# A change to a kernel

A Trainium2 kernel in raw Bass. Each change is traced through the code before it is run; then its result is given, and at the end why.

## The inputs

From the reference program:

~~~python
D_MODEL = 2048
BATCH = 1
SEQ = 256
DEPTH = 1
DEC_BATCH = 8
DEC_SEQ = 1
PAST_LEN = 2048
PAGE_SIZE = 128
MIX_WIDTH = D_MODEL
GLA_WIDTH = MIX_WIDTH // 2
RWKV_WIDTH = MIX_WIDTH - GLA_WIDTH
GLA_HEADS = 4
GLA_DV = GLA_WIDTH // GLA_HEADS
GLA_DK = GLA_DV // 2
GLA_KEY_WIDTH = GLA_HEADS * GLA_DK
GLA_GATE_RANK = 16
GLA_GATE_NORMALIZER = 16.0
GLA_CHUNK = 64
RWKV_HEAD = 64
RWKV_HEADS = RWKV_WIDTH // RWKV_HEAD
RWKV_W_RANK = 64
RWKV_A_RANK = 64
RWKV_G_RANK = 128
GLA_SPLITS = (GLA_KEY_WIDTH, GLA_KEY_WIDTH, GLA_WIDTH, GLA_GATE_RANK, GLA_WIDTH)
RWKV_SPLITS = (RWKV_WIDTH, RWKV_W_RANK, RWKV_WIDTH, RWKV_WIDTH, RWKV_A_RANK, RWKV_G_RANK)
GLA_COLS = sum(GLA_SPLITS)
RWKV_COLS = sum(RWKV_SPLITS)
IN_COLS = GLA_COLS + RWKV_COLS
N_GROUPS = 4
EXPERTS_PER_GROUP = 8
TOP_K_IN_GROUP = 2
EXPERT_FF = 512
NORM_EPS = 1e-6
GLA_NORM_EPS = 1e-5
RWKV_GN_EPS = 64e-5
kernel_name = 'hymba_gla_rwkv7_hmoe_adaln'
~~~

The reference program's inputs, by name, type and shape:

~~~text
x_prompt: float32 [1, 256, 2048]
x_sample: float32 [8, 1, 2048]
state_gla: float32 [1, 8, 4, 128, 256]
state_rwkv: float32 [1, 8, 16, 64, 64]
state_shift: float32 [1, 8, 3328]
c_prompt: float32 [1, 2048]
c_sample: float32 [8, 2048]
w_ada: float32 [1, 2048, 12288]
b_ada: float32 [1, 12288]
norm_mix: float32 [1, 2048]
norm_ffn: float32 [1, 2048]
w_in: float32 [1, 2048, 6416]
gla_gate_w2: float32 [1, 16, 512]
gla_gate_b: float32 [1, 512]
gla_norm: float32 [1, 256]
rwkv_mu: float32 [1, 3328]
rwkv_w0: float32 [1, 1024]
rwkv_w2: float32 [1, 64, 1024]
rwkv_a0: float32 [1, 1024]
rwkv_a2: float32 [1, 64, 1024]
rwkv_g2: float32 [1, 128, 1024]
rwkv_k_k: float32 [1, 1024]
rwkv_k_a: float32 [1, 1024]
rwkv_r_k: float32 [1, 16, 64]
rwkv_gn_w: float32 [1, 1024]
rwkv_gn_b: float32 [1, 1024]
w_out: float32 [1, 2048, 2048]
w_router_group: float32 [1, 2048, 4]
w_router_expert: float32 [1, 2048, 32]
w_exp_gate: float32 [1, 4, 8, 2048, 512]
w_exp_up: float32 [1, 4, 8, 2048, 512]
w_exp_down: float32 [1, 4, 8, 512, 2048]
norm_final: float32 [2048]
w_ada_final: float32 [2048, 4096]
b_ada_final: float32 [4096]
~~~

## The kernel

This version passes the check below. Parts that the changes do not touch are left out, as marked.

~~~python
from contextlib import ExitStack
import numpy as np
import concourse.bass as bass
from concourse import mybir
F32 = mybir.dt.float32
F32R = mybir.dt.float32r
I32 = mybir.dt.int32
ALU = mybir.AluOpType
ACT = mybir.ActivationFunctionType
AX = mybir.AxisListType
P = 128
D = 2048
# ... lines 13 to 19 left out
BANK = 512
# ... lines 21 to 24 left out
CH = 64
NCH = NP_ // CH
RCOLS = 3328
GCOLS = 3088
NG, NE, FF = 4, 8, 512
NEXP = NG * NE
# ... lines 31 to 45 left out
def hymba_layer(nc, x_prompt, x_sample, state_gla, state_rwkv, state_shift, c_prompt, c_sample,
# ... lines 47 to 51 left out
    ctx = ExitStack()
    with ctx:
        sems = {}
        def S(name):
            if name not in sems:
                sems[name] = ctx.enter_context(nc.semaphore(name))
            return sems[name]
# ... lines 59 to 76 left out
        def sb(name, cols, rows=P, dt=F32):
            return ctx.enter_context(nc.sbuf_tensor(name, [rows, cols], dt))
        sizes = (("ring", (MOE_SLOTS - 1) * RING + KD * NT), ("ht", KD * NT), ("g2", 1024), ("pj", NTILE * NT))
        with ExitStack() as parts:
            ring_r, ht_r, g2_r, pj_r = (parts.enter_context(nc.sbuf_tensor(f"{name}_parts", [P, cols], F32R))
# ... lines 82 to 86 left out
        xt = xt_flat[:].rearrange("p (k n) -> p k n", n=NT)
        ht = ht_flat[:].rearrange("p (k n) -> p k n", n=NT)
        pj = pj_flat[:].rearrange("p (k n) -> p k n", n=NT)
        mod = sb("mod", 8 * KD * COND)[:].rearrange("p (s k n) -> p s k n", s=8, n=COND)
        vecs = sb("vecs", V_END)
        ident = sb("ident", P)
        ones = sb("ones", P)
        bones = sb("bones", P)
        ct = sb("ct", KD * CPAD)[:].rearrange("p (k n) -> p k n", n=CPAD)
        lm = sb("lm", 8 * P)[:].rearrange("p (l n) -> p l n", n=P)
        mstrict = sb("mstrict", P)
        gla_at = sb("gla_at", 7)
        om_mu = sb("om_mu", 26)
        gw2, kz = g2[0:GATE_RANK, 0:512], g2[0:NS, :].rearrange("p (b d) -> p b d", d=GLA_DK)
        misc = sb("misc", 1040)
        head_at = sb("head_at", 30)
        om_ka = sb("om_ka", 8)
        ada_row = sb("ada_row", BANK)
        rstd = sb("rstd", NT)[:]
        tmp_s = sb("tmp_s", NS)[:]
        gscale = sb("gscale", KD * COND)[:].rearrange("p (k n) -> p k n", n=COND)
# ... lines 108 to 114 stand in the diff
        w_hi = ring_r[:, MIX_SLOTS * RING:(MIX_SLOTS + 1) * RING].rearrange("p (m k c) -> p m k c", m=2, c=P)
        ht_hi = ring_r[:, (MOE_SLOTS - 1) * RING:].rearrange("p (k n) -> p k n", n=NT)
        ht_lo = ht_r[:].rearrange("p (k n) -> p k n", n=NT)
        gl_w = g2[:, 512:768].rearrange("p (k c) -> p k c", c=GATE_RANK)
        gl_lo, gl_hi = (g2_r[:, at:at + 256].rearrange("p (k c) -> p k c", c=GATE_RANK) for at in (512, 768))
        shift_row = pj_flat[0:NS, 1280:1280 + RCOLS]
        vec_rows = pj_flat[:, 0:3 * P].rearrange("p (g c) -> p g c", c=P)
        idx_f = pj_flat[:, 512:640].bitcast(I32)
        idx_p = pj_flat[:, 640:768].bitcast(I32)
        idx_x = pj_flat[:, 768:896].bitcast(I32)
        xor_f = pj_flat[:, 896:1024]
        tri_f = pj_flat[:, 1024:1152]
        ge_f = pj_flat[:, 1152:1280]
        s3 = ring[:, 3 * RING:4 * RING]
        shift_out = ta[0:COND, 4864:4864 + RCOLS]
        cum = xt_flat[:, 0:1024]
        cum4 = cum.rearrange("p (h n) -> p h n", n=NP_)
        e_flat = xt_flat[:, 1024:2048]
        z4 = xt_flat[:, 1024:2080].rearrange("p (h n) -> p h n", n=NT)
        at0 = xt_flat[:, 2080:3104].rearrange("p (h n) -> p h n", n=NP_)
        at1 = xt_flat[:, 3104:3616].rearrange("p (h n) -> p h n", n=P)
# ... lines 136 to 155 left out
        rr, rk, rv = pj[:, TR:TR + 8, :], pj[:, TK7:TK7 + 8, :], pj[:, TV7:TV7 + 8, :]
# ... lines 157 to 160 left out
        y8 = ht[:, 8:16, :]
        W_RT = [(k, pj_flat[:, (TWA if k < 7 else TGL) * NT + k % 7 * 36:(TWA if k < 7 else TGL) * NT + (k % 7 + 1) * 36])
                for k in range(14)] + [(k, rstd[:, (k - 14) * 36:(k - 13) * 36]) for k in (14, 15)]
        w_rt = [at for _, at in W_RT]
# ... lines 165 to 167 left out
        sh_turned = xt_flat[:, 0:BANK]
        lt, mk = (ta[:, i * 1024:(i + 1) * 1024].rearrange("p (j a n) -> p j a n", a=2, n=CH) for i in range(2))
        ttm = ta[:, 2048:3072].rearrange("p (f a j n) -> p f a j n", f=2, a=2, n=CH)
        lo = [ta[:, 3072 + i * 512:3584 + i * 512].rearrange("p (j n) -> p j n", n=CH) for i in range(2)]
        st, v_t, b_t, k_t = (s3[:, i * 512:(i + 1) * 512].rearrange("p (j n) -> p j n", n=CH) for i in range(4))
        pm, um, sa = (ta[:, 6208 + i * 512:6720 + i * 512].rearrange("p (j n) -> p j n", n=CH) for i in range(3))
        cmask, ceye = lm[:, :, 0:CH], lm[:, 7, 0:CH]
        mboth, mturn = lm[:, 0:2, CH:P], lm[:, 2, CH:P]
# ... lines 176 to 179 left out
        sr_new = pm
# ... lines 181 to 184 left out
        at = [0]
        def room(cols):
            at[0] += cols
            return pj_flat[:, at[0] - cols:at[0]]
# ... lines 189 to 193 left out
        pick, le, oh_1, oh_2 = (room(3 * NE).rearrange("p (c e) -> p c e", e=NE) for _ in range(4))
        g_exp, oh_g = (room(3 * NG).rearrange("p (c g) -> p c g", g=NG) for _ in range(2))
        top_g, top_1, top_2, least, e2, w_1, w_2 = (room(3) for _ in range(7))
# ... lines 197 to 199 left out
        sg_at = at[0]
# ... lines 201 to 205 left out
        y_hi, y_lo = (pj_r[:, at[0] + i * D:at[0] + (i + 1) * D] for i in range(2))
# ... lines 207 to 211 left out
        assert at[0] + 2 * D <= NTILE * NT
# ... lines 213 to 217 left out
        eight = misc[:, 384:392]
# ... lines 219 to 259 left out
        block = ctx.enter_context(nc.Block())
# ... lines 261 to 283 left out
        GROUPS = [slice(c * CH, (c + 1) * CH) for c in range(NCH)] + [slice(NP_, NT)]
# ... lines 285 to 291 left out
        def y_end(b):
            if b < 8:
                cols = slice((b // 2) * BANK, (b // 2 + 1) * BANK)
# ... lines 295 to 303 left out
        def _(sp):
# ... lines 305 to 316 left out
            def in_load(u, parts):
# ... lines 318 to 322 left out
                for at, col, width in parts:
                    sp.dma_start(w[:, :, at:at + width], w_in[0, :, col:col + width].rearrange("(k p) c -> p k c", p=P))\
# ... lines 325 to 350 left out
            def ada_load2(weights, sec, at, peeled=0, pieces=range(PIECES)):
                for i in pieces:
# ... lines 353 to 358 left out
                    src = weights[:, bass.ds(at * D, D)].rearrange("(k p) c -> p k c", p=P)
# ... lines 360 to 363 left out
            for tile, part, col, width in SHIFT_PARTS:
                at = tile * P + part
                sp.dma_start(ss_prompt[0, :, col:col + width], shift_out[0:1, at:at + width]).then_inc(S("ss_out"), 16)
                sp.dma_start(ss_sample[0, :, col:col + width], shift_out[1:COND, at:at + width])\
# ... lines 368 to 420 left out
            for b in (0, 1, 2, 3, 4, 5, 6, 7):
# ... lines 422 to 425 left out
                cols = slice((b // 2) * BANK, (b // 2 + 1) * BANK)
# ... lines 427 to 432 left out
        def _(pool):
# ... lines 434 to 445 left out
            for h in range(2):
                r = slice(RD * h, RD * h + RD)
# ... lines 448 to 451 left out
            for tile, part, col, width in SHIFT_PARTS:
                at = tile * P + part
                pool.dma_start(shift_row[:, at:at + width], state_shift[0, :, col:col + width])\
# ... lines 455 to 474 left out
            def masks_apart():
                mlink = Chain(pool, "consts", N_CONSTS)
                mlink(pool.tensor_copy(lm[CH:P, :, 0:CH], lm[CH:P, :, CH:P]))
                for h in range(2):
                    r = slice(CH * h, CH * h + CH)
                    for a, op in enumerate((ALU.is_gt, ALU.is_ge)):
                        mlink(pool.affine_select(out=lm[r, a, CH:P], in_=ones[r, 0:CH], compare_op=op, fill=0.0, base=0,
                                                 pattern=[[1, CH]], channel_multiplier=-1))
                mlink(pool.memset(mturn, 0.0))
                odd = ceye.rearrange("p (m a) -> p m a", a=2)[:, :, 1:2]
# ... lines 485 to 502 left out
            for first, last in ((0, 7), (7, 14), (14, 16)):
                at = (pj_flat[:, TWA * NT:TWA * NT + 252], pj_flat[:, TGL * NT:TGL * NT + 252], rstd[:, 0:72])[first // 7]
                at = at.rearrange("p (k c) -> p k c", c=NG + NEXP)
                rows = slice(first * P, last * P)
                pool.dma_start(at[:, :, 0:NG], w_router_group[0, rows].rearrange("(k p) c -> p k c", p=P))\
                    .then_inc(S("rt_in"), 16)
                pool.dma_start(at[:, :, NG:NG + NEXP], w_router_expert[0, rows].rearrange("(k p) c -> p k c", p=P))\
# ... lines 510 to 531 left out
            for n in range(RD // SI):
                rows = slice(n * SI, (n + 1) * SI)
# ... lines 534 to 559 left out
            for h in range(2):
                r = slice(RD * h, RD * h + RD)
# ... lines 562 to 575 left out
            rlink(pool.iota(eight, pattern=[[1, NE]], base=0, channel_multiplier=0, allow_small_or_imprecise_dtypes=True))
# ... lines 577 to 594 left out
            for i, b in enumerate(END_ACT):
                pool.wait_ge(S("yo_a"), i + 1)
                dst, row, _ = y_end(b)
                pool.tensor_tensor(dst, dst, row, ALU.add).then_inc(S("yo_p"), 1)
        @block.scalar
        def _(act):
# ... lines 601 to 611 left out
            for g, group in enumerate(rows):
                at = 0
                for v in group:
                    if isinstance(v, tuple):
                        v, c = v
                        act.dma_start(vec_rows[at:at + 1, g, c:c + RD], v.rearrange("(r c) -> r c", c=RD))\
                            .then_inc(S("vec_in"), 16)
                        at += c // RD
                    else:
                        n = v.shape[0] // P
                        act.dma_start(vec_rows[at:at + n, g, :], v.rearrange("(r c) -> r c", c=P))\
                            .then_inc(S("vec_in"), 16)
                        at += n
# ... lines 625 to 632 left out
            def ada(sec):
# ... lines 634 to 638 left out
                act.copy(early_row if sec in (2, 3) else ada_row[:], pb[7][:]).then_inc(S("ada_evac"), 1)
            for k in range(KD):
                act.wait_ge(S("xT_ps"), k + 1)
                act.copy(xt[:, k, :], pb[2 + k % 4][:, 0:NT]).then_inc(S("xT_evac"), 1)
# ... lines 643 to 652 left out
            def hi(q):
                act.copy(ht_hi[:, 4 * q:4 * q + 4, :], ht[:, 4 * q:4 * q + 4, :]).then_inc(S("h_hi"), 1)
            def weight_hi(t):
# ... lines 656 to 659 left out
                act.copy(w_hi[:, t % 2], weight_tile(ring, in_slot(t), t % 2)).then_inc(S("w_hi"), 1)
            def evac(t):
                act.wait_ge(S("in_ps"), t + 1)
                src, d = pb[t % 2][:, 0:NT], IN_DEST[t]
                if t >= GLA_TILES:
                    act.activation(pj[:, d, :], src, ACT.Identity, scale=om_mu[:, d - TR:d - TR + 1])
                    act.copy(so_raw[:, d - TR, :], src[:, NP_ - 1:NT]).then_inc(S("ev_a"), 1)
# ... lines 667 to 691 left out
            act.copy(gl_hi, gl_w).then_inc(once("gl_hi")[0], 1)
# ... lines 693 to 725 left out
            def v_out(i):
                act.wait_ge(S("vt_ps"), i + 1)
                act.copy(v_tok[:, i // 2, (i % 2) * BANK:(i % 2 + 1) * BANK], pb[6][:]).then_inc(S("vt_evac"), 1)
# ... lines 729 to 744 left out
            for b in range(2):
                last = act.copy(v_row[:, b * BANK:(b + 1) * BANK], pb[6 + b][0:NS, :])
# ... lines 747 to 750 left out
            for c in range(TC):
                last = act.copy(kd_tok[:, c, :], pb[6 + c][:])
# ... lines 753 to 755 left out
            act.copy(k_row, pb[2][0:NS, :]).then_inc(once("ks_evac")[0], 1)
            def o_out(b):
                act.wait_ge(S("go_ps"), b + 1)
                act.copy(o_gla[:, 2 * b:2 * b + 2, 0:NP_], pb[GO_BANKS[b]][:].rearrange("p (t n) -> p t n", n=NP_))\
# ... lines 760 to 769 left out
            for i in range(2):
                last = act.copy(sg_new[:, 2 * i:2 * i + 2, :], pb[6 + i][:].rearrange("p (h e) -> p h e", e=GLA_DV))
# ... lines 772 to 783 left out
            def rows_out(i):
                act.wait_ge(S("gs_om"), 4 * i + 4)
                for a in range(2):
                    last = act.copy(o_rows[:, a, i * BANK:(i + 1) * BANK], pb[6 + a][:])
                last.then_inc(S("or_evac"), 1)
            def rate_out(first, n):
                for i in range(first, first + n):
                    t = i % 8
                    act.wait_ge(S("rs_ps"), i + 1)
                    dst, at = ((t0, V_W0), (rb, V_A0))[i // 8]
                    act.activation(dst[:, t, :], pb[2 + i % 4][:, 0:NT], ACT.Sigmoid, bias=vecs[:, at + t:at + t + 1])\
# ... lines 795 to 811 left out
            for a in range(2):
                for i in range(2):
                    last = act.copy(o_gla[:, 4 * i:4 * i + 4, NP_ + 4 * a:NP_ + 4 * a + 4],
# ... lines 815 to 847 left out
            act.copy(ht[:, 0:8, :], o_gla).then_inc(once("gla_moved")[0], 1)
            act.wait_ge(S("ev_a"), GLA_TILES // 2 + 26)
            for b in range(7):
                act.wait_ge(S("so_ps"), b + 1)
                n = min(BANK, RCOLS - b * BANK)
                act.copy(shift_out[:, b * BANK:b * BANK + n], pb[b % 2][0:COND, 0:n]).then_inc(S("so_evac"), 1)
            act.wait_ge(*once("kk_done"))
            for v, src in ((0, rr), (2, rk), (3, rv), (4, ra), (5, rb)):
                last = act.copy(sv[:, :, v, :], src[:, :, NP_:NT])
            last.then_inc(once("sv_rest")[0], 1)
            act.wait_ge(*once("sv_ps"))
            for b in range(2):
                last = act.copy(sv_row[:, b * BANK:(b + 1) * BANK], pb[b][0:48, :])
            last.then_inc(once("sv_evac")[0], 1)
            act.wait_ge(S("ss_out"), 16 * 2 * len(SHIFT_PARTS))
            def out_hi(ks):
                act.copy(ht_hi[:, ks, :], ht[:, ks, :]).then_inc(S("o_hi"), 1)
            def gn_square(n):
                g = GROUPS[n]
                act.wait_ge(S("gn_dve"), gn_step(n, 0))
                act.activation(ra[:, :, g], y8[:, :, g], ACT.Square).then_inc(S("gn_act"), 1)
# ... lines 869 to 873 left out
            def eight(bank):
                return pb[bank][:].rearrange("p (j n) -> p j n", n=CH)
            P_BANKS = (0, 2)
            for c in range(NCH):
                def inverse_out(l):
                    for hf in range(2):
                        js = slice(4 * hf, 4 * hf + 4)
                        act.wait_ge(S("iv_p"), c * 10 + (2 * l - 1 + hf))
                        act.copy(pm[:, js, :], eight(P_BANKS[hf])[:, 0:4, :]).then_inc(S("iv_pe"), 1)
                def turned_out(i, dst, bank):
                    act.wait_ge(S("ck_v"), c * 3 + (i + 1))
                    act.copy(dst, eight(bank)).then_inc(S("ck_ve"), 1)
                turned_out(0, v_t, 5)
                if c == 0:
                    out_hi(slice(0, 8))
                inverse_out(1)
                turned_out(1, b_t, 6)
                inverse_out(2)
                turned_out(2, k_t, 5)
                inverse_out(3)
                if c == 0:
                    act.wait_ge(*once("sh_rows_ps"))
                    act.copy(sh_turned, pb[6][:]).then_inc(once("sh_rows_ev")[0], 1)
                act.wait_ge(S("ck_u"), c + 1)
                act.copy(um, eight(3)).then_inc(S("ck_ue"), 1)
                if c > 0:
                    gn_square(c - 1)
                inverse_out(4)
                ada(c + 4)
                if c > 0:
                    gn_sqrt(c - 1)
                inverse_out(5)
                for hf in range(2):
# ... lines 907 to 913 stand in the diff
                s, m = out_slot(t // 2), t % 2
                act.wait_ge(S(f"ring_full{s}"), out_loads(t // 2))
                if t >= 2:
                    act.wait_ge(S("out_ps"), t - 1)
                act.copy(w_hi[:, m], weight_tile(ring, s, m)).then_inc(S("w_hi"), 1)
            def x_out(k):
                act.wait_ge(S("xT_ps"), KD + k + 1)
                act.copy(xt[:, k, 0:NP_], pb[X_BANKS[k % 2]][:, 0:NP_]).then_inc(S("xT_evac"), 1)
            act.wait_ge(S("ck_y"), 2 * NCH)
            out_weight_hi(0)
            gn_square(NCH - 1)
            out_weight_hi(1)
            gn_sqrt(NCH - 1)
            gn_square(NCH)
            gn_sqrt(NCH)
            x_out(0)
            x_out(1)
            for i in range(2):
                act.wait_ge(S("gn_dve"), gn_step(NCH, 2))
                act.wait_ge(S("state_out"), 48)
                out_hi(slice(8 + 4 * i, 12 + 4 * i))
# ... lines 935 to 944 left out
            def mid_out(k):
                act.wait_ge(S("h2t_ps"), k + 1)
                act.copy(h_tok[:, :, :, 8 * k:8 * k + 8], pb[7][:, 0:NP_].rearrange("p (c x k) -> p c k x", c=TC, k=KD))
                act.copy(hs_tok[:, :, 8 * k:8 * k + 8], pb[7][0:NS, NP_:NP_ + P].rearrange("p (x k) -> p k x", k=KD))\
# ... lines 949 to 962 left out
            act.copy(lg_t, pb[6][0:NG + NEXP, 0:NT]).then_inc(once("lg_evac")[0], 1)
# ... lines 964 to 974 left out
            def sh_out(b):
                act.wait_ge(S("sh_ps"), b + 1)
                if b < 4:
                    act.copy(sh_rows[:, b * BANK:(b + 1) * BANK], pb[3 + b % 4][:]).then_inc(S("sh_evac"), 1)
                else:
                    act.copy(shs_rows, pb[3 + b % 4][:, 0:P]).then_inc(S("sh_evac"), 1)
# ... lines 981 to 990 left out
            def moe_act(ps):
                moe_gather_out(ps * GA, 0)
                if isinstance(ps, int):
                    sh_out(4)
                    act.activation(y_hi, xt[:, 0:8, 0:NP_], ACT.Copy, scale=0.0)
                    for n in range(4):
                        act.activation(y_lo[:, n * BANK:(n + 1) * BANK], xt[:, 0:2, 0:NP_], ACT.Copy, scale=0.0)\
# ... lines 998 to 1001 left out
                with act.Fori(0, NPAIRS) as i:
# ... lines 1003 to 1007 left out
                    act.copy(pwt[:, 0:NP_], pb[7][:, 0:NP_]).then_inc(S("m_wte"), 1)
                    moe_gather_out(ps * GA + i * 4 + 4, 0)
                    act.wait_ge(S("m_hp"), t + 1)
                    act.copy(hid_t, pb[6][:].rearrange("p (c s) -> p c s", s=P)).then_inc(S("m_ht"), 1)
                    for n in range(4):
# ... lines 1013 to 1016 left out
                        act.copy(y_hi[:, n * BANK:(n + 1) * BANK], pb[2 + n][:]).then_inc(S("m_yh"), 1)
# ... lines 1018 to 1035 left out
            for b in END_ACT:
                act.wait_ge(S("yo_ps"), b + 1)
                dst, _, c = y_end(b)
# ... lines 1039 to 1042 left out
        def _(dve):
# ... lines 1044 to 1063 left out
            def vec(at, n, m):
                return vecs[:, at:at + n].unsqueeze(2).to_broadcast([P, n, m])
# ... lines 1066 to 1105 left out
            def h_low(q):
                k4_ = slice(4 * q, 4 * q + 4)
# ... lines 1108 to 1167 left out
            def level_diff(l):
                b, ref = levels(cum, NP_ >> l)
                e, _ = levels(e_flat, NP_ >> l)
# ... lines 1171 to 1282 left out
            link(dve.memset(keep.rearrange("p (c n) -> p c n", n=CH)[:, :, 0:1], 0.0))
# ... lines 1284 to 1341 left out
                return x[:, :, 0:NP_]
            dve.wait_ge(S("cw_exp"), 3)
            for hf in range(2):
                js = slice(4 * hf, 4 * hf + 4)
                link(dve.scalar_tensor_tensor(out=ra[:, js, 0:NP_], in0=ra[:, js, 0:NP_], scalar=-1.0, in1=t2[:, js, 0:NP_],
                                              op0=ALU.mult, op1=ALU.mult))
                for t in range(4 * hf, 4 * hf + 4):
                    last = dve.scalar_tensor_tensor(out=t2[:, t, :], in0=rr[:, t, :], scalar=vecs[:, V_RK + t:V_RK + t + 1],
                                                    in1=rk[:, t, :], op0=ALU.mult, op1=ALU.mult)
                last.then_inc(S("ck_in"), 1)
                dve.wait_ge(S("ck_in"), 2 * hf + 1)
                for x, d in ((rr, t0), (rk, t1), (rb, t1)):
                    last = dve.tensor_tensor(x[:, js, 0:NP_], x[:, js, 0:NP_], d[:, js, 0:NP_], ALU.mult)
                last.then_inc(S("ck_in"), 1)
            dve.tensor_copy(wc, pr(t0).rearrange("p t (c n) -> p t c n", n=CH)[:, :, :, CH - 1])
            dve.wait_ge(S("ck_in"), 4)
            dve.memset(st, 0.0).then_inc(once("ck_zero")[0], 1)
            dve.wait_ge(*once("gla_moved"))
            dve.wait_ge(S("consts"), N_CONSTS + N_MASKS)
            def over(m, *lead):
                for _ in lead:
                    m = m.unsqueeze(1)
                return m.to_broadcast([P, *lead, m.shape[-1]])
            L = lt[:, :, 0, :]
            T_BANKS = (1, 4)
            def pairs(x):
                return x.rearrange("p (f j) n -> p f j n", f=2)
            def sums(bank, g):
                n = g.stop - g.start
                return pb[bank][:, 0:8 * n].rearrange("p (t n) -> p t n", n=n)
            def bonus_out(n):
                g = GROUPS[n]
                dve.wait_ge(S("bonus_ps"), (1 if n == 0 else 2 if n == NCH else n + 2))
                dve.tensor_tensor(bonus[:, :, g], sums(6, g), rv[:, :, g], ALU.mult).then_inc(S("bonus_ev"), 1)
            def gn_centre(n, bank):
                g = GROUPS[n]
                dve.wait_ge(S("gn_ps"), gn_step(n, 0))
                dve.scalar_tensor_tensor(out=y8[:, :, g], in0=sums(bank, g), scalar=-1.0 / RD, in1=y8[:, :, g],
                                         op0=ALU.mult, op1=ALU.add).then_inc(S("gn_dve"), 1)
            def gn_variance(n, bank):
                g = GROUPS[n]
                dve.wait_ge(S("gn_ps"), gn_step(n, 1))
                dve.tensor_scalar(rb[:, :, g], sums(bank, g), 1.0 / RD, GN_EPS, ALU.mult, ALU.add).then_inc(S("gn_dve"), 1)
            def gn_finish(n, bank):
                g = GROUPS[n]
                dve.wait_ge(S("gn_act"), 2 * n + 2)
                link(dve.reciprocal(rb[:, :, g], rb[:, :, g]))
                for t in range(8):
                    last = dve.scalar_tensor_tensor(out=y8[:, t, g], in0=y8[:, t, g], scalar=vecs[:, V_GW + t:V_GW + t + 1],
                                                    in1=rb[:, t, g], op0=ALU.mult, op1=ALU.mult)
                link(last)
                for t in range(8):
                    last = dve.scalar_tensor_tensor(out=y8[:, t, g], in0=y8[:, t, g], scalar=vecs[:, V_GBI + t:V_GBI + t + 1],
                                                    in1=bonus[:, t, g], op0=ALU.add, op1=ALU.add)
                link(last)
                dve.wait_ge(S("gn_ps"), gn_step(n, 2))
                dve.tensor_tensor(y8[:, :, g], y8[:, :, g], sums(bank, g), ALU.mult).then_inc(S("gn_dve"), 1)
            for c in range(NCH):
                def masked(hf, dst, bank, count):
                    dve.wait_ge(S("ck_g"), c * 3 + (hf + 1))
                    both = mboth.unsqueeze(1).to_broadcast([P, 4, 2, CH])
                    dve.tensor_tensor(dst[:, 4 * hf:4 * hf + 4], pb[bank][:].rearrange("p (j a n) -> p j a n", a=2, n=CH),
                                      both, ALU.mult).then_inc(S("ck_m"), 1)
                def level_of(l):
                    dve.tensor_tensor(lo[l % 2], L, over(cmask[:, l, :], 8), ALU.mult).then_inc(S("iv_lo"), 1)
                masked(0, lt, 0, 1)
                masked(1, lt, 2, 2)
                dve.wait_ge(S("ck_m"), c * 4 + 2)
                level_of(0)
                dve.wait_ge(S("ck_g"), c * 3 + 3)
                both = ttm[:, :, 1]
# ... lines 1413 to 1419 stand in the diff
                masked(0, mk, 1, 3)
                masked(1, mk, 3, 4)
                if c == 1:
                    dve.tensor_copy(xt[:, :, NP_:NT], x_kept).then_inc(once("x_back")[0], 1)
                    dve.wait_ge(*once("x_back"))
                if c == 0:
                    dve.wait_ge(S("o_hi"), 1)
                    dve.tensor_tensor(ht_lo[:, 0:8, :], ht[:, 0:8, :], ht_hi[:, 0:8, :].bitcast(F32), ALU.subtract)\
                        .then_inc(S("out_lo"), 1)
                for l in range(1, 6):
                    if l == 3:
                        bonus_out(c)
                        if c == 0:
                            bonus_out(NCH)
                    if l == 5 and c == 0:
                        dve.wait_ge(*once("shx_ps"))
                        dve.tensor_copy(shx, pb[6][:, 0:KD * COND].rearrange("p (k n) -> p k n", n=COND))
                        dve.tensor_copy(shw_e, pb[6][0:NG + NEXP, 256:256 + COND]).then_inc(once("shx_ready")[0], 1)
                        dve.wait_ge(*once("shw_ps"))
                        dve.tensor_copy(shw[:, 0, :], pb[6][:, 0:36])
                        dve.tensor_copy(shw[0:NS, 1, :], pb[6][0:NS, 36:72]).then_inc(once("shw_ready")[0], 1)
                    if l == 4 and c > 0:
                        gn_centre(c - 1, 6)
                    if l == 5 and c > 0:
                        gn_variance(c - 1, 6)
                    if l < 5:
                        if l > 1:
                            dve.wait_ge(S("iv_p"), c * 10 + (2 * l - 2))
                        else:
                            dve.wait_ge(S("ck_tt0"), c * 2 + 2)
                        level_of(l + 1)
                    for hf in range(2):
# ... lines 1452 to 1459 stand in the diff
                    dve.scalar_tensor_tensor(out=gscale[:, :, :], in0=mod[:, M_SC2], scalar=1.0, in1=vec(V_NFFN, KD, COND),
                                             op0=ALU.add, op1=ALU.mult).then_inc(S("mod_g"), 1)
                if c > 0:
                    gn_finish(c - 1, 6)
                for hf in range(2):
                    n = c * 2 + hf
                    js = slice(4 * hf, 4 * hf + 4)
                    dve.wait_ge(S("ck_y"), n + 1)
                    dve.tensor_tensor(st[:, js, :], st[:, js, :], pb[T_BANKS[hf]][:, 0:256].rearrange("p (j n) -> p j n", n=CH),
                                      ALU.add).then_inc(S("ck_sadd"), 1)
                    dve.wait_ge(S("ck_sadd"), n + 1)
                    dve.tensor_tensor(st[:, js, :], st[:, js, :],
                                      wc[:, js, c:c + 1].to_broadcast([P, 4, CH]), ALU.mult).then_inc(S("ck_s"), 1)
            dve.wait_ge(*once("ys_ps"))
            dve.wait_ge(S("ck_yev"), NCH)
            for h in range(2):
                last = dve.tensor_copy(y8[RD * h:RD * h + RD, :, NP_:NT],
                                       pb[5][0:RD, 0:P].rearrange("p (b t h) -> p h t b", b=NS, h=2)[:, h])
            last.then_inc(once("y_all")[0], 1)
            dve.wait_ge(*once("y_all"))
# ... lines 1480 to 1488 left out
            for i in range(2):
                ks = slice(8 + 4 * i, 12 + 4 * i)
# ... lines 1491 to 1531 left out
            def first_max(x, n, top, one_hot):
# ... lines 1533 to 1535 left out
                link(dve.scalar_tensor_tensor(out=c, in0=c, scalar=-64.0, in1=eight[:, 0:n].unsqueeze(1).to_broadcast([P, 3, n]),
# ... lines 1537 to 1596 left out
            def moe_dve(ps):
# ... lines 1598 to 1611 left out
                with dve.Fori(0, NPAIRS) as i:
# ... lines 1613 to 1616 left out
                    for q in range(2):
                        r = slice(SLOT * q, SLOT * q + SLOT)
# ... lines 1619 to 1627 left out
                    for n in range(4):
                        dve.wait_ge(S("m_yh"), t * 4 + n + 1)
                        cols = slice(n * BANK, (n + 1) * BANK)
# ... lines 1631 to 1683 left out
        def _(pe):
# ... lines 1685 to 1694 left out
            def ada_piece(sec, i):
# ... lines 1696 to 1705 left out
                for j in range(2):
                    k = 2 * i + j
                    for g in range(4):
                        last = pe.matmul(pb[7][g * CPAD:(g + 1) * CPAD, :], ct[:, k, :],
                                         w[:, j, g * BANK:(g + 1) * BANK], start=(k == 0), stop=(k == KD - 1))
# ... lines 1711 to 1718 left out
            def early_pieces(t):
                for j in range(early_from(t), early_from(t + 1)):
# ... lines 1721 to 1724 left out
                    for g in range(4):
                        last = pe.matmul(pb[7][g * CPAD:(g + 1) * CPAD, :], ct[:, k, :],
                                         early_slot(j)[:, g * BANK:(g + 1) * BANK], start=(k == 0), stop=(k == KD - 1))
# ... lines 1728 to 1760 left out
            for g, (at, n) in enumerate(((V_ADA, 128), (V_NMIX, 80), (V_W0, 56))):
                last = pe.transpose(pb[1][:, at:at + n], vec_rows[0:n, g, :], ident[0:n, 0:n])
# ... lines 1763 to 1771 left out
            def project(out, hi, lo, first=0, end=KD, as_split=False):
                for k in range(first, end):
# ... lines 1774 to 1776 left out
                    pe.matmul(out, lo[:, k, :], ht_hi[:, k, :], start=False, stop=False)
                    last = pe.matmul(out, hi[:, k, :], ht_hi[:, k, :], start=False, stop=(k == KD - 1))
                return last
            def in_tile(t, between=None):
# ... lines 1781 to 1786 left out
                out, hi, lo = pb[m][:, 0:NT], w_hi[:, m], weight_tile(ring_r, in_slot(t), m)
                if between is not None:
                    project(out, hi, lo, 0, 8)
                    sample_out(between)
                    project(out, hi, lo, 8).then_inc(S("in_ps"), 1)
                else:
                    project(out, hi, lo, as_split=(t == 0)).then_inc(S("in_ps"), 1)
# ... lines 1794 to 1828 left out
            def sample_out(j):
                h, a = j // 2, j % 2
                pe.wait_ge(S("gs_s"), j + 1)
                for g in range(4):
                    at = NP_ + 4 * a + g
                    last = pe.matmul(pb[6 + a][g * CPAD:(g + 1) * CPAD, (h % 2) * GLA_DV:(h % 2 + 1) * GLA_DV],
                                     pj[:, TQ + h, at - CPAD + 1:at + 1], gs[j % 4][:, g, :], start=True, stop=True)
                last.then_inc(S("gs_om"), 1)
            def low_rank(first, n):
                for i in range(first, first + n):
                    r = slice(RD * (i // 8), RD * (i // 8) + RD)
# ... lines 1840 to 2052 left out
                pe.wait_ge(S("ada_mod"), 4)
                for j in range(4):
                    for g in range(4):
                        last = pe.matmul(pb[6][g * CPAD:g * CPAD + COND, j * P:(j + 1) * P], mod[:, M_SH2, 4 * g + j, :], ident[:],
                                         start=True, stop=True)
                last.then_inc(once("sh_rows_ps")[0], 1)
            def shift_turned():
                pe.wait_ge(*once("sh_rows_ev"))
                for k in range(KD):
                    for g in range(4):
                        pe.matmul(pb[6][g * CPAD:(g + 1) * CPAD, k * COND:(k + 1) * COND],
                                  sh_turned.rearrange("p (x k) -> p x k", k=KD)[:, :, k], ident[:, g * CPAD:g * CPAD + COND],
                                  start=True, stop=True)
                pe.wait_ge(S("rt_in"), 96)
                for k in range(KD):
                    last = pe.matmul(pb[6][0:NG + NEXP, 256:256 + COND], w_rt[k], mod[:, M_SH2, k, :],
                                     start=(k == 0), stop=(k == KD - 1))
                last.then_inc(once("shx_ps")[0], 1)
            def shift_logits():
                pe.wait_ge(*once("shx_ready"))
                some = ident[0:NG + NEXP, 0:NG + NEXP]
# ... lines 2074 to 2085 stand in the diff
            def of(x):
                return lambda r, j: x[r, j, :]
            for c in range(NCH):
                now = slice(c * CH, (c + 1) * CH)
                def inverse_step(l):
                    for hf in range(2):
                        if l == 1:
                            pe.wait_ge(S("ck_tt0"), c * 2 + 2)
# ... lines 2094 to 2100 stand in the diff
                        pe.wait_ge(S("iv_pe"), c * 10 + (2 * l - 1 + hf))
                        if l == 1:
# ... lines 2103 to 2116 stand in the diff
                        for r in HEADS:
                            last = pe.matmul(pb[bank][r, j * CH:(j + 1) * CH], src[r, j, now], ceye[r, :], start=True, stop=True)
                    last.then_inc(S("ck_v"), 1)
                if c > 0:
                    pe.wait_ge(S("ck_s"), c * 2)
                    pe.wait_ge(S("ck_yev"), c)
                pe.wait_ge(S("ck_in"), 4)
                for hf in range(2):
                    for x, bank in zip((rb, rk), G_BANKS[hf]):
                        for j in HALF[hf]:
                            for r in HEADS:
                                last = pe.matmul(pb[bank][r, (j - 4 * hf) * P:(j - 4 * hf + 1) * P], x[r, j, now],
                                                 r_in[r, :, j, now], start=True, stop=True)
                    last.then_inc(S("ck_g"), 1)
                for j in ALL:
                    for r in HEADS:
                        last = pe.matmul(pb[4][r, j * CH:(j + 1) * CH], ra[r, j, now], rb[r, j, now], start=True, stop=True)
                last.then_inc(S("ck_g"), 1)
                turned(0, rv, 5)
                ada_piece(c + 4, 4)
                inverse_step(1)
                turned(1, rb, 6)
                inverse_grow(1)
                ada_piece(c + 4, 5)
                inverse_step(2)
                pe.wait_ge(S("ck_ve"), c * 3 + 1)
                turned(2, rk, 5)
                pe.wait_ge(S("ck_ve"), c * 3 + 2)
                whole(6, t2, GROUPS[c]).then_inc(S("bonus_ps"), 1)
                inverse_grow(2)
                if c == 0:
                    pe.wait_ge(S("bonus_ev"), 1)
                    whole(6, t2, GROUPS[NCH]).then_inc(S("bonus_ps"), 1)
                ada_piece(c + 4, 6)
                inverse_step(3)
                pe.wait_ge(S("ck_m"), c * 4 + 4)
                pe.wait_ge(*once("ck_zero"))
# ... lines 2154 to 2160 stand in the diff
                        last = pe.matmul(o[h], mk[r, j, 0, :], v_t[r, j, :], start=False, stop=True)
                last.then_inc(S("ck_u"), 1)
                if c > 0:
                    pe.wait_ge(S("bonus_ev"), c + 2)
                    whole(6, y8, GROUPS[c - 1]).then_inc(S("gn_ps"), 1)
                inverse_grow(3)
                ada_piece(c + 4, 7)
                if c == 0:
                    shift_turned()
                inverse_step(4)
                if c > 0:
                    pe.wait_ge(S("gn_act"), 2 * c - 1)
                    whole(6, ra, GROUPS[c - 1]).then_inc(S("gn_ps"), 1)
                inverse_grow(4)
                if c < 3:
                    ada_piece(c + 5, 0)
                inverse_step(5)
                if c == 0:
                    shift_logits()
                    pe.wait_ge(*once("shw_ready"))
                pe.wait_ge(S("bonus_ev"), c + 2)
                if c > 0:
                    pe.wait_ge(S("gn_dve"), gn_step(c - 1, 1))
                ada_turn(c + 4)
                inverse_grow(5)
                if c < 3:
                    ada_piece(c + 5, 1)
# ... lines 2188 to 2194 stand in the diff
                    gate(c - 1, 6)
                if c < 3:
                    ada_piece(c + 5, 2)
                pe.wait_ge(S("ck_ve"), c * 3 + 3)
                for hf in range(2):
# ... lines 2200 to 2212 stand in the diff
                            last = pe.matmul(o, v_t[r, j, :], mk[r, j, 1, :], start=False, stop=True)
                    last.then_inc(S("ck_y"), 1)
                if c < 3:
                    ada_piece(c + 5, 3)
            pe.wait_ge(S("ck_s"), 2 * NCH)
            pe.wait_ge(S("ck_yev"), NCH)
            for t in ALL:
                for r in HEADS:
                    last = pe.matmul(pb[0][r, t * CH:(t + 1) * CH], st[r, t, :], ceye[r, :], start=True, stop=True)
            last.then_inc(once("sr_ps")[0], 1)
            pe.wait_ge(S("ys_row"), RD // SI)
            pe.transpose(pb[5][0:RD, 0:P], y_row, ident[:]).then_inc(once("ys_ps")[0], 1)
            L, SAMPLES = NCH - 1, NCH
            pe.wait_ge(S("gn_dve"), gn_step(NCH - 2, 2))
            whole(6, y8, GROUPS[L]).then_inc(S("gn_ps"), 1)
            pe.wait_ge(*once("y_all"))
            whole(2, y8, GROUPS[SAMPLES]).then_inc(S("gn_ps"), 1)
            def x_turn_again(k):
                if k >= 2:
                    pe.wait_ge(S("xT_evac"), KD + k - 1)
                for c in range(TC):
# ... lines 2234 to 2344 left out
            def moe_step(t, step):
# ... lines 2346 to 2355 left out
                else:
                    w = [slot(moe_slot(step, q)).rearrange("p (k f) -> p k f", f=D) for q in range(2)]
                    for n in range(4):
                        for j in range(2):
                            c = (step - 4) * 2 + j
                            for q in range(2):
                                last = pe.matmul(pb[2 + n][SLOT * q:SLOT * q + SLOT, :], hid_t[:, c, SLOT * q:SLOT * q + SLOT],
                                                 w[q][:, j, n * BANK:(n + 1) * BANK], start=(c == 0), stop=(c == 3))
# ... lines 2364 to 2484 left out
def kernel(**inputs):
# ... lines 2486 to 2498 left out
    return tuple(r.results[0][f"out_{name}"] for name, _ in _OUTS)
~~~

## The check

Each version is built for the chip and then run in the instruction-level simulator with its race detector on. The run must end, and the outputs must be finite and agree with the reference within bounds. A version can fail by a data race, a semaphore race, a deadlock, NaN or inf, wrong values, a read of memory that it has not written, or a refusal by the build. The simulator fills memory that was never written with NaN and refuses most reads of bytes that still belong to an earlier tile. The race detector takes semaphore waits and drains, with what follows from them, as order. Queue order serves between TensorE's matmuls and transposes, except in the row-tile case below; on another engine it does not order a compute instruction's write after an earlier compute instruction's read, whatever the distance. It also counts as data races, when nothing orders them, two engines on one PSUM bank and 32-partition quadrant, reads included; two matmuls from different row tiles of one tiling mode into one bank and quadrant; and two Pool instructions in which different Q7 cores both read or both write the same 16 partitions, the cores being counted from each operand's start partition. A wait on an engine's compute instruction covers its earlier compute instructions. Most reads of SBUF or PSUM bytes last written under another tensor's name are refused, padding included.

## Change 1, to the kernel above

~~~diff
--- before.py
+++ after.py
@@ -108,7 +108,9 @@
         early_row = pj_flat[:, TWA * NT:TWA * NT + BANK]
         shs = ada_row[:, 0:26 * NS].rearrange("p (t n) -> p t n", n=NS)
         so_raw = ada_row[:, 26 * NS:26 * (NS + COND)].rearrange("p (t n) -> p t n", n=COND)
-        pb = [ctx.enter_context(nc.psum_tensor(f"pb{i}", [P, BANK], F32)) for i in range(8)]
+        pb_all = ctx.enter_context(nc.psum_tensor("pb", [P, 8 * BANK], F32))
+        pb = [pb_all[:, i * BANK:(i + 1) * BANK] for i in range(8)]
+        t_pair = pb_all[:].rearrange("p (b x) -> p b x", b=8)[:, 1:5:3, :]
         x_tok = ta[:, 0:TC * D].rearrange("p (c d) -> p c d", d=D)
         x_row = ta[0:NS, TC * D:TC * D + D]
         c_row = ta[0:COND, TC * D + D:TC * D + 2 * D]
@@ -907,7 +909,10 @@
                     act.wait_ge(S("ck_sa"), c * 2 + (hf + 1))
                     act.copy(sa[:, 4 * hf:4 * hf + 4, :], eight(P_BANKS[hf])[:, 0:4, :]).then_inc(S("ck_sae"), 1)
                 act.wait_ge(S("ck_y"), c * 2 + 2)
-                act.copy(y8[:, :, c * CH:(c + 1) * CH], eight(3)).then_inc(S("ck_yev"), 1)
+                for h in range(2):
+                    r, other = slice(CH * h, CH * h + CH), slice(CH - CH * h, P - CH * h)
+                    last = act.copy(y8[r, :, c * CH:(c + 1) * CH], eight(3)[other])
+                last.then_inc(S("ck_yev"), 1)
             act.wait_ge(*once("sr_ps"))
             act.copy(sr_new, eight(0)).then_inc(once("sr_evac")[0], 1)
             def out_weight_hi(t):
@@ -1413,7 +1418,9 @@
                 dve.tensor_tensor(both, pb[4][:].rearrange("p (f j n) -> p f j n", f=2, n=CH), over(mturn, 2, 4), ALU.mult)\
                     .then_inc(S("ck_tt0"), 1)
                 dve.wait_ge(S("iv_lo"), c * 6 + 1)
-                dve.tensor_tensor(ttm[:, :, 0], pairs(lo[0]), over(ceye, 2, 4), ALU.add)
+                for h in range(2):
+                    r, other = slice(CH * h, CH * h + CH), slice(CH - CH * h, P - CH * h)
+                    dve.tensor_tensor(ttm[other, :, 0], pairs(lo[0])[r], over(ceye, 2, 4)[r], ALU.add)
                 dve.wait_ge(S("ck_tt0"), c * 2 + 1)
                 dve.tensor_tensor(both, both, over(ceye, 2, 4), ALU.add).then_inc(S("ck_tt0"), 1)
                 level_of(1)
@@ -1452,8 +1459,8 @@
                         dve.wait_ge(S("iv_t"), c * 10 + (2 * l - 1 + hf))
                         n = 2 if l < 5 else 1
                         now = ttm[:, hf, 0:n]
-                        dve.tensor_tensor(now, now, pb[T_BANKS[hf]][:, 0:n * 256].rearrange("p (a j n) -> p a j n", a=n, n=CH),
-                                          ALU.add).then_inc(S("iv_tn"), 1)
+                        grown = t_pair[:, 0:n, hf * 256:(hf + 1) * 256].rearrange("p a (j n) -> p a j n", n=CH)
+                        dve.tensor_tensor(now, now, grown, ALU.add).then_inc(S("iv_tn"), 1)
                 ada(c + 4)
                 if c == 0:
                     dve.wait_ge(S("ada_mod"), 5)
@@ -2074,12 +2081,13 @@
                 pe.matmul(pb[6][:, 0:36], shw_e[:, 0:1].to_broadcast([NG + NEXP, P]), some, start=True, stop=True)
                 pe.matmul(pb[6][0:NS, 36:72], shw_e[:, 1:COND], some, start=True, stop=True).then_inc(once("shw_ps")[0], 1)
             HEADS = [slice(CH * h, CH * h + CH) for h in range(2)]
+            CROSS = list(zip(HEADS, reversed(HEADS)))
             G_BANKS, P_BANKS, T_BANKS = ((0, 1), (2, 3)), (0, 2), (1, 4)
-            def each(out, lhs, rhs, js, start=True, stop=True, at=0):
+            def crossed(out, lhs, rhs, js):
                 for j in js:
-                    for r in HEADS:
-                        last = pe.matmul(pb[out][r, at + (j - js[0]) * CH:at + (j - js[0] + 1) * CH], lhs[r, j, :], rhs(r, j),
-                                         start=start, stop=stop)
+                    for r, other in CROSS:
+                        last = pe.matmul(pb[out][other, (j - js[0]) * CH:(j - js[0] + 1) * CH], lhs[r, j, :], rhs(r, j),
+                                         start=True, stop=True)
                 return last
             HALF = (range(4), range(4, 8))
             ALL = range(8)
@@ -2094,7 +2102,7 @@
                         else:
                             pe.wait_ge(S("iv_tn"), c * 10 + (2 * l - 3 + hf))
                         pe.wait_ge(S("iv_lo"), c * 6 + (l + 1))
-                        each(P_BANKS[hf], lo[l % 2], lambda r, j: ttm[r, hf, 1, j - 4 * hf, :], HALF[hf])\
+                        crossed(P_BANKS[hf], lo[l % 2], lambda r, j: ttm[r, hf, 1, j - 4 * hf, :], HALF[hf])\
                             .then_inc(S("iv_p"), 1)
                 def inverse_grow(l):
                     for hf in range(2):
@@ -2103,14 +2111,13 @@
                             pe.wait_ge(S("ck_m"), c * 4 + 3)
                         tt = ttm[:, hf, 0]
                         for j in range(4):
+                            at = slice(hf * 256 + j * CH, hf * 256 + (j + 1) * CH)
                             for r in HEADS:
-                                last = pe.matmul(pb[T_BANKS[hf]][r, j * CH:(j + 1) * CH], pm[r, 4 * hf + j, :], tt[r, j, :],
-                                                 start=True, stop=True)
-                        if l < 5:
-                            for j in range(4):
-                                for r in HEADS:
-                                    last = pe.matmul(pb[T_BANKS[hf]][r, 256 + j * CH:256 + (j + 1) * CH], tt[r, j, :],
-                                                     pm[r, 4 * hf + j, :], start=True, stop=True)
+                                last = pe.matmul(pb[T_BANKS[0]][r, at], pm[r, 4 * hf + j, :], tt[r, j, :], start=True, stop=True)
+                            if l < 5:
+                                for r, other in CROSS:
+                                    last = pe.matmul(pb[T_BANKS[1]][other, at], tt[r, j, :], pm[r, 4 * hf + j, :],
+                                                     start=True, stop=True)
                         last.then_inc(S("iv_t"), 1)
                 def turned(i, src, bank):
                     for j in ALL:
@@ -2154,7 +2161,7 @@
                 if c == 0:
                     shift_rows()
                 for j in ALL:
-                    o = [pb[3][r, j * CH:(j + 1) * CH] for r in HEADS]
+                    o = [pb[3][other, j * CH:(j + 1) * CH] for _, other in CROSS]
                     for h, r in enumerate(HEADS):
                         pe.matmul(o[h], ra[r, j, now], st[r, j, :], start=True, stop=False)
                     for h, r in enumerate(HEADS):
@@ -2188,7 +2195,7 @@
                 for hf in range(2):
                     pe.wait_ge(S("iv_tn"), c * 10 + (9 + hf))
                     pe.wait_ge(S("ck_ue"), c + 1)
-                    each(P_BANKS[hf], ttm[:, hf, 0], of(um[:, 4 * hf:4 * hf + 4]), range(4)).then_inc(S("ck_sa"), 1)
+                    crossed(P_BANKS[hf], ttm[:, hf, 0], of(um[:, 4 * hf:4 * hf + 4]), range(4)).then_inc(S("ck_sa"), 1)
                 if c > 0:
                     pe.wait_ge(S("late_in"), 16)
                     pe.wait_ge(S("ada_mod"), c + 5)
@@ -2200,13 +2207,13 @@
                     pe.wait_ge(S("ck_sae"), c * 2 + (hf + 1))
                     for j in HALF[hf]:
                         grown = [pb[T_BANKS[hf]][r, (j - 4 * hf) * CH:(j - 4 * hf + 1) * CH] for r in HEADS]
-                        y = [pb[3][r, j * CH:(j + 1) * CH] for r in HEADS]
+                        y = [pb[3][other, j * CH:(j + 1) * CH] for _, other in CROSS]
                         for r, o in zip(HEADS, grown):
                             pe.matmul(o, b_t[r, j, :], sa[r, j, :], start=True, stop=False)
+                        for r, o in zip(HEADS, y):
+                            pe.matmul(o, st[r, j, :], rr[r, j, now], start=True, stop=False)
                         for r, o in zip(HEADS, grown):
                             pe.matmul(o, k_t[r, j, :], v_t[r, j, :], start=False, stop=True)
-                        for r, o in zip(HEADS, y):
-                            pe.matmul(o, st[r, j, :], rr[r, j, now], start=True, stop=False)
                         for r, o in zip(HEADS, y):
                             pe.matmul(o, sa[r, j, :], lt[r, j, 1, :], start=False, stop=False)
                         for r, o in zip(HEADS, y):
~~~

### Trace

1. The hunks in order.
 - (a) Eight PSUM tensors `pb0`..`pb7` become one `pb_all` [128, 4096] fp32. `pb[i]` is a 512-column slice, and `t_pair` is banks 1 and 4 (`1:5:3`).
 - (b) ACT's y copy from bank 3 to `y8` becomes two copies that swap partition halves, with `ck_yev` on the second.
 - (c) DVE's write of `ttm[:, :, 0]` becomes two half-swapping adds.
 - (d) DVE's growth add reads `t_pair` instead of `pb[T_BANKS[hf]]`.
 - (e) `each` becomes `crossed`: row half r writes output half `other`.
 - (f) `inverse_step` uses `crossed` into banks 0 and 2.
 - (g) `inverse_grow` puts the first product in bank 1 and the second in bank 4, with hf selecting columns 0:256 or 256:512.
 - (h) The U product goes crossed into bank 3.
 - (i) The sa product goes crossed into banks 0 and 2.
 - (j) The y product goes crossed into bank 3, and two inner loops swap order.

2. Hunk (a), size and operands. 8 × 512 × 4 bytes is 16 KiB per partition, which is all of PSUM and the same as eight 2 KiB tensors. Each matmul output still lies inside one 512-column slice. `pb_all[:].rearrange("p (b x) -> p b x", b=8)[:, 1:5:3, :]` selects b = 1 and b = 4, giving [128, 2, 512] with a step of 1536 elements along the partition. Dim 0 remains the partition. The DVE add takes one PSUM input and one SBUF input, so the one-PSUM-tensor limit holds. The operand is legal. Every write and read now carries the one name, so the other-tensor rule does not arise within PSUM.

3. Hunk (c), layout. `ttm[other, :, 0]` = `lo[0][r] + ceye[r]`. For h=0, r=0:64 and other=64:128; for h=1 it is the reverse. Both inputs start at the same partition and only the output moves, so no input pair starts in different quadrants. Slot a=0 then holds the heads swapped, while slot a=1 (`both`) stays straight. Neither half-add increments, but the later `both` add increments `ck_tt0` to c*2+2. A wait on that covers the earlier DVE instructions, and PE waits on it at l=1. Ordered.

4. Hunks (f) and (g), values. Are the halves consistent?
 - `crossed(P_BANKS[hf], lo[l % 2], ttm[r, hf, 1, ...])` takes straight operands and writes `other`, so `pm` is swapped.
 - `pe.matmul(pb[T_BANKS[0]][r, at], pm[r, ...], tt[r, j, :])` has both operands swapped and a swapped result in bank 1, matching slot a=0.
 - `pe.matmul(pb[T_BANKS[1]][other, at], tt[r, j, :], pm[r, ...])` has swapped operands and a crossed output, so bank 4 is straight, matching slot a=1.

 `grown` is [128, n, 4, 64] with a=0 from bank 1 and a=1 from bank 4, the same shape as `ttm[:, hf, 0:n]`. At l=5, n=1 and only bank 1 is read, while PE skips bank 4. Values agree.

5. Hunks (h), (i), (j), (b), values. U goes to bank 3 swapped, and `um` is a straight copy, so it is swapped. sa is `ttm[:, hf, 0]` (swapped) times `um` (swapped), crossed, hence straight. y takes straight `st`, `rr`, `sa`, `lt`, `v_t`, `mk` and crosses into bank 3. The ACT copies read `eight(3)[other]` into `y8[r]`, which undoes it. For each y block the first matmul has start=True, and the loop order only places it earlier. `ck_yev` sits on the second ACT copy and covers the first. Values close.

6. Row tiles. Do any two unordered matmuls from different row tiles reach one bank and quadrant?
 - Bank 1 in growth is fed diagonally and bank 4 crossed, so each quadrant has one row tile there.
 - Bank 4 earlier held the diagonal `ra`/`rb` product. DVE reads it before `ck_tt0` reaches c*2+1, and `inverse_step(1)` waits c*2+2 before the first growth.
 - Bank 3 held diagonal G products. The wait `ck_m` ≥ c*4+4 precedes U.
 - Banks 0 and 2 held G products consumed by `ck_m` c*4+1 and c*4+2. `iv_lo` ≥ c*6+2 comes from `level_of(1)`, later on DVE, so its increment covers them.
 - Bank 4 in the state update is diagonal again for hf=1, after the wait for `iv_tn` c*10+10.

 No conflict of this kind.

7. Hunks (d) and (g), two engines on one bank. Before, hf=0 used bank 1 and hf=1 used bank 4. Now both hf use both banks, separated only by columns. Can DVE's read for hf=0 meet PE's writes for hf=1? Take c=0, l=1.
 - PE at hf=0 waits `iv_pe` ≥ 1 and `ck_m` ≥ 3, writes columns 0:256 of banks 1 and 4, and increments `iv_t` to 1.
 - PE at hf=1 waits `iv_pe` ≥ 2 and `ck_m` ≥ 3, then writes columns 256:512 of banks 1 and 4, all four quadrants, and increments `iv_t` to 2.
 - DVE at hf=0 waits `iv_t` ≥ 1, reads `t_pair[:, 0:2, 0:256]`, meaning banks 1 and 4 in all quadrants, and increments `iv_tn` to 1.

 PE at hf=1 would need `iv_tn` ≥ 1, or something after it.

8. Does another wait give that order indirectly? `iv_pe` = 2 is ACT's copy of bank 2 after `iv_p` ≥ 2. That matmul is in `inverse_step(1)`, whose hf=1 waits are `ck_tt0` ≥ 2 and `iv_lo` ≥ 2. All are DVE increments placed before the growth add. `ck_m` ≥ 3 is `masked(0, mk, 1, 3)`, also before it. In the other direction, DVE waits only for `iv_t` = 1, not 2. So neither access follows the other. Columns differ, but the Trainium skill's PSUM page says a different address in the same bank and quadrant still collides, and that guarding must be by bank and quadrant.

9. Middle and last trips. At c=1, l=3, PE hf=1 waits `iv_pe` ≥ 16, from ACT after `iv_p` 16, itself behind `iv_tn` ≥ 14 (the l=2 adds). DVE's l=3, hf=0 add raises `iv_tn` to 15, which is outside that chain. At c=3, l=5, PE hf=1 waits `iv_pe` ≥ 40, behind `iv_tn` ≥ 38; the DVE hf=0 add raises 39. Bank 1 alone collides there. The open pair recurs on every level of every chunk.

10. Deadlock. `iv_t`, `iv_tn`, `iv_p` and `iv_pe` still get two increments per level and ten per chunk, so the printed waits are all met. No cycle is added.

11. Weighing. Shapes, head layout, counts and row tiles close. The fault is the PE growth write for hf=1 against the DVE growth read for hf=0 in banks 1 and 4, unordered on any schedule and first met at c=0, l=1. The forecast is a data race reported as a PSUM bank conflict.

Verdict before the run: it fails with a data race (chance of passing: 4 in 100).

### Result

The version failed with a data race.

~~~text
PsumBankConflict: PSUM bank conflict (core 0): DVE READ(pb) and the earlier PE WRITE(pb) both use PSUM bank 1, partitions 0-31, and nothing orders them: the earlier instruction is PE instruction #3292 and engine DVE is only synchronized with PE instructions through #3279.
Prior Instruction I-7475 :  PE Matmult out=[dt.float32@pb_set+960:[[4096, 64], [1, 64]]] in=[dt.float32@ring_set+19136:[[24704, 64], [1, 64]], dt.float32@ring_set+23040:[[24704, 64], [1, 64]]] start_tensor_calc=True stop_tensor_calc=True tile_size=(64, 64) tile_position=(0, 0) 
Current Instruction I-2811 : DVE TensorTensor wait:S[iv_t]>=1 out=[dt.float32@ring_set+18432:[[24704, 128], [1, 512]]] in=[dt.float32@ring_set+18432:[[24704, 128], [1, 512]], dt.float32@pb_set+512:[[4096, 128], [1536, 2], [1, 256]]] op=AluOpType.add  update:S[iv_tn]++1
~~~

## Trying a fix

Step 7 found this fault. The reported PE write at `pb`+960 is bank 1, column 448: hf=1, j=3 of `inverse_grow`. The DVE growth add holding only `iv_t`>=1 is synchronized through PE #3279, not #3292. PE needs the hf=0 add's `iv_tn` before writing hf=1.

~~~diff
--- before.py
+++ after.py
@@ -2110,4 +2110,6 @@
                         if l == 1:
                             pe.wait_ge(S("ck_m"), c * 4 + 3)
+                        if hf == 1:
+                            pe.wait_ge(S("iv_tn"), c * 10 + (2 * l - 1))
                         tt = ttm[:, hf, 0]
                         for j in range(4):
~~~

The hf=0 add raises `iv_tn` to c*10+2l-1, so hf=1 writes follow its reads; the next level already waits for the hf=1 add in `inverse_step`. The new risk is a deadlock. Before that add, DVE waits for `bonus_ps`, `gn_ps`, `shx_ps` and `shw_ps`, which PE raises earlier than the matching growth, so no cycle appears. Counts stay unchanged. A hidden bank or row-tile fault remains possible but unlikely. Chance of passing: 88 in 100.

The patched version passed the check.

The run confirms that the added wait ends the race and that no deadlock, second bank conflict or wrong value shows; the version was not run on a chip. The patch cures the fault. It gives up the overlap of PE's hf=1 growth with DVE's hf=0 add. Another place is DVE's hf=0 wait, raised to `iv_t` ≥ `c * 10 + 2 * l`, so that the read follows both writes; it gives up the same overlap and was not run. No run tested a single hunk alone.

## Why change 1 failed

The deciding rule is conflict by bank and 32-partition quadrant, whatever the columns; the check and the Trainium skill's PSUM page agree. In the passing kernel `pb[T_BANKS[hf]]` kept hf=0 in bank 1 and hf=1 in bank 4, so no wait was needed between the halves.

A run on a chip would be harmed when the two overlap: the page measured `PSUM_COLLISION` and wrong read data for TensorE writes against VectorE reads, disjoint columns included. This kernel on a chip: not run.

The trace in hindsight. Steps 7 and 8 decided it, and both hold: one names the pair of accesses, the other shows that no wait orders them. The first run settles the doubt about indirect order through ACT. It stopped at c=0, l=1, so it did not test step 9; the counts there, recounted, hold. The patched version ran to the end and passed, which bears out the closings on layout, row tiles and values for the version as a whole.

To carry over. When a change regroups PSUM banks, check whether accesses of two engines that were in separate banks now share a bank and 32-partition quadrant, and whether some wait orders them, in either direction; disjoint columns do not separate two engines.
